# A change to a kernel

A Trainium2 kernel in Tile. Each change is traced through the code before it is run; then its result is given, and at the end why.

## The inputs

From the reference program:

~~~python
D_MODEL = 1024
BATCH = 1
SEQ = 1024
DEPTH = 1
HEAD_DIM = D_MODEL // 16
CONV_HEADS = 6
POOL_GROUPS = 4
SGU_HEADS = 6
CONV_W = CONV_HEADS * HEAD_DIM
POOL_W = POOL_GROUPS * HEAD_DIM
SGU_W = SGU_HEADS * HEAD_DIM
D_MIX = CONV_W + POOL_W + SGU_W
D_IN = 3 * CONV_W + POOL_W + 2 * SGU_W
CONV_K = 3
POOL_WINDOWS = (2, 4, 8, 16)
CHUNK = 128
N_EXPERTS = 32
N_GROUPS = 4
EXPERTS_PER_GROUP = N_EXPERTS // N_GROUPS
TOP_K = 2
D_FF = D_MODEL // 2
ROW_BLOCK = 128
ADA_CHUNKS = 6
DEEPNORM_ALPHA = (2 * DEPTH) ** 0.25
DEEPNORM_BETA = (8 * DEPTH) ** -0.25
LN_EPS = 1e-5
kernel_name = "hybrid_conv_pool_sgu_grouped_moe_deepnorm"
_drawn_inputs = setup_inputs
def setup_inputs(seed: int = 0) -> dict:
    key = jax.random.key(seed)
    ks = jax.random.split(key, 24)
    f32 = jnp.float32
    nrm = lambda k, shape, sc: jax.random.normal(k, shape, f32) * sc
    L, D = DEPTH, D_MODEL
    return {
        "x": nrm(ks[0], (BATCH, SEQ, D), 1.0),
        "c": nrm(ks[1], (BATCH, D), 1.0),
        "w_ada": nrm(ks[2], (L, D, ADA_CHUNKS * D), 0.5 * D ** -0.5),
        "b_ada": nrm(ks[3], (L, ADA_CHUNKS * D), 0.01),
        "w_in": nrm(ks[4], (L, D, D_IN), D ** -0.5),
        "conv_w": nrm(ks[5], (L, CONV_K, CONV_W), CONV_K ** -0.5),
        "conv_b": nrm(ks[6], (L, CONV_W), 0.01),
        "pool_w": nrm(ks[7], (L, POOL_GROUPS, HEAD_DIM, HEAD_DIM), HEAD_DIM ** -0.5),
        "pool_scale": 1.0 + nrm(ks[8], (L, POOL_W), 0.1),
        "sgu_ln_g": 1.0 + nrm(ks[9], (L, SGU_W), 0.01),
        "sgu_ln_b": nrm(ks[10], (L, SGU_W), 0.01),
        "sgu_w": nrm(ks[11], (L, SGU_HEADS, CHUNK, CHUNK), CHUNK ** -0.5),
        "sgu_b": 1.0 + nrm(ks[12], (L, SGU_HEADS, CHUNK), 0.01),
        "w_out": nrm(ks[13], (L, D_MIX, D), DEEPNORM_BETA * D_MIX ** -0.5),
        "ln1_g": 1.0 + nrm(ks[14], (L, D), 0.01),
        "ln1_b": nrm(ks[15], (L, D), 0.01),
        "w_router": nrm(ks[16], (D, N_EXPERTS), D ** -0.5),
        "b_router": nrm(ks[17], (N_EXPERTS,), 0.01),
        "w_gate": nrm(ks[18], (L, N_EXPERTS, D, D_FF), D ** -0.5),
        "w_up": nrm(ks[19], (L, N_EXPERTS, D, D_FF), D ** -0.5),
        "w_down": nrm(ks[20], (L, N_EXPERTS, D_FF, D), DEEPNORM_BETA * D_FF ** -0.5),
        "ln2_g": 1.0 + nrm(ks[21], (L, D), 0.01),
        "ln2_b": nrm(ks[22], (L, D), 0.01),
    }
def setup_inputs(seed=0):
    import zlib
    import numpy as np
    out = dict(_drawn_inputs(seed))
    spreads = {}
    factors = {'b_ada': 3.76,
     'conv_b': 23.793,
     'pool_scale': 6.601,
     'sgu_ln_g': 23.529,
     'sgu_ln_b': 37.513,
     'sgu_b': 25.058,
     'ln1_g': 4.267,
     'ln1_b': 4.443,
     'b_router': 5.821,
     'ln2_g': 170.983,
     'ln2_b': 172.814}
    for name, (base, spread) in spreads.items():
        noise = np.random.default_rng([zlib.crc32(name.encode()), seed]).standard_normal(out[name].shape)
        drawn = base * np.exp(spread * noise) if base else spread * noise
        out[name] = __import__('jax').numpy.asarray(drawn.astype(out[name].dtype))
    for name, factor in factors.items():
        out[name] = (out[name] * factor).astype(out[name].dtype)
    return out
~~~

## The kernel

This version passes the check below. Parts that the changes do not touch are left out, as marked.

~~~python
from contextlib import ExitStack
import concourse.bass as bass
import concourse.tile as tile
from concourse import mybir
from concourse._compat import with_exitstack
F32 = mybir.dt.float32
F32R = mybir.dt.float32r
BF = mybir.dt.bfloat16
I32 = mybir.dt.int32
U32 = mybir.dt.uint32
AF = mybir.ActivationFunctionType
OP = mybir.AluOpType
AX = mybir.AxisListType
PSUM = bass.MemoryType.PSUM
DRAM = bass.MemoryType.DRAM
P = 128
D = 1024
S = 1024
NT = S // P
KD = D // P
HD = 64
CW = 6 * HD
PW = 4 * HD
SW = 6 * HD
WINS = (2, 4, 8, 16)
NE = 32
NG = 4
EPG = NE // NG
FF = 512
KF = FF // P
ALPHA = 2.0 ** 0.25
EPS = 1e-5
NOTOK = 1 << 16
NOID = 2048
NR = 18
AHEAD, FADE = 8, 12
LAST = 2, 2, 3, 0
@with_exitstack
def hybrid_trunk(ctx: ExitStack, tc: tile.TileContext, x, c, w_ada, b_ada, w_in, conv_w, conv_b,
                 pool_w, pool_scale, sgu_ln_g, sgu_ln_b, sgu_w, sgu_b, w_out, ln1_g, ln1_b,
                 w_router, b_router, w_gate, w_up, w_down, ln2_g, ln2_b, out):
    nc = tc.nc
    x = x[0]
    out = out[0]
    w_ada, b_ada, w_in, conv_w, conv_b = w_ada[0], b_ada[0], w_in[0], conv_w[0], conv_b[0]
    pool_w, pool_scale, sgu_w, sgu_b = pool_w[0], pool_scale[0], sgu_w[0], sgu_b[0]
    w_out, w_gate, w_up, w_down = w_out[0], w_gate[0], w_up[0], w_down[0]
    const = ctx.enter_context(tc.tile_pool(name="const", bufs=1))
    rp = ctx.enter_context(tc.tile_pool(name="rp", bufs=NR))
    qp = ctx.enter_context(tc.tile_pool(name="qp", bufs=12))
    sm = ctx.enter_context(tc.tile_pool(name="sm", bufs=2))
    zps = ctx.enter_context(tc.tile_pool(name="zps", bufs=3, space=PSUM))
    tps = ctx.enter_context(tc.tile_pool(name="tps", bufs=2, space=PSUM))
    dram = ctx.enter_context(tc.tile_pool(name="dram", bufs=1, space=DRAM))
    ctx.enter_context(tc.manual_schedule())
    def rt(shape, name, dt=F32):
        return rp.tile(shape, dt, tag="r", name=name)
    def qt(shape, name, dt=F32):
        return qp.tile(shape, dt, tag="q", name=name)
    def small(shape, name, dt=F32, bufs=2):
        return sm.tile(shape, dt, name=name, tag=name, bufs=bufs)
    def zp(name):
        return zps.tile([P, 2, 512], F32, tag="z", name=name)
    def tp(name):
        return tps.tile([P, 512], F32, tag="t", name=name)
    def flat(ps):
        return ps.rearrange("p a b -> p (a b)")
    def bcast(v, n):
        return bass.AP(tensor=v.tensor, offset=v.offset, ap=[[0, P], [1, n]])
    crow = qt([KD, P], "crow")
    nc.scalar.dma_start(crow, c.rearrange("o (k p) -> (o k) p", p=P))
    rows = qt([30, P], "rows")
    def load_rows():
        for r0, v in ((0, b_ada[0:2 * D].rearrange("(b p) -> b p", p=P)), (16, conv_w.rearrange("j (b p) -> (j b) p", p=P)),
                      (25, conv_b.rearrange("(b p) -> b p", p=P)), (28, pool_scale.rearrange("(b p) -> b p", p=P))):
            nc.scalar.dma_start(rows[r0:r0 + v.shape[0]], v)
    load_rows()
    jp = qt([P, P], "jp", I32)
    nc.gpsimd.iota(jp, pattern=[[1, P]], base=0, channel_multiplier=-1)
    ident = const.tile([P, P], F32, name="ident")
    nc.vector.tensor_scalar(ident, jp, 0.0, None, op0=OP.is_equal)
    upper = const.tile([P, P], BF, name="upper")
    nc.vector.tensor_scalar(upper, jp, 0.0, None, op0=OP.is_ge)
    before = const.tile([P, P], BF, name="before")
    nc.vector.tensor_scalar(before, jp, 0.0, None, op0=OP.is_gt)
    ones = const.tile([P, P], F32, name="ones")
    nc.vector.memset(ones, 1.0)
    ones_b = const.tile([P, P], BF, name="ones_b")
    nc.vector.memset(ones_b, 1.0)
    tid = const.tile([P, NT], I32, name="tid")
    nc.gpsimd.iota(tid, pattern=[[P, NT]], base=0, channel_multiplier=1)
    eid = const.tile([P, NE], F32, name="eid")
    nc.gpsimd.iota(eid, pattern=[[1, NE]], base=0, channel_multiplier=0,
                   allow_small_or_imprecise_dtypes=True)
    gkey = const.tile([P, NG], F32, name="gkey")
    nc.gpsimd.iota(gkey, pattern=[[-1, NG]], base=NG, channel_multiplier=0,
                   allow_small_or_imprecise_dtypes=True)
    rcnt = const.tile([P, 2, 16], F32, name="rcnt")
    cnt = qt([P, 16], "cnt")
    nc.gpsimd.iota(cnt, pattern=[[1, 16]], base=1, channel_multiplier=0,
                   allow_small_or_imprecise_dtypes=True)
    for g, win in enumerate(WINS):
        h0 = HD * (g % 2)
        nc.vector.tensor_scalar(rcnt[h0:h0 + HD, g // 2], cnt[h0:h0 + HD], float(win), None, op0=OP.min)
    nc.vector.reciprocal(rcnt, rcnt)
    warm = const.tile([1, 1], F32, name="warm")
    eps = const.tile([P, 1], F32, name="eps")
    nc.vector.memset(eps, EPS)
    ct_ps = tp("ct_ps")
    nc.tensor.transpose(ct_ps[:, :KD], crow, ident[:KD, :KD])
    cact = const.tile([P, KD], F32, name="cact")
    nc.scalar.activation(cact, ct_ps[:, :KD], AF.Silu)
    par = const.tile([P, 30], F32, name="par")
    def turn_rows():
        ps = tp("pt_ps")
        nc.tensor.transpose(ps[:, :30], rows, ident[:30, :30])
        nc.vector.tensor_copy(par, ps[:, :30])
        nc.vector.tensor_scalar(par[:, KD:2 * KD], par[:, KD:2 * KD], 1.0, None, op0=OP.add)
    pw = const.tile([P, 2, P], F32, name="pw")
    nc.gpsimd.memset(pw, 0.0)
    wr = const.tile([P, KD, NE], F32, name="wr")
    br = const.tile([P, NE], F32, name="br")
    sgu = rt([P, 15, P], "sgu")
    wst, bs, lnv = sgu[:, 0:6], sgu[:, 6:9], sgu[:, 9:15].rearrange("p (i a) b -> p i (a b)", i=2)
    def load_params():
        sw_raw = qt([P, 6, P], "sw_raw")
        nc.sync.dma_start(sw_raw, sgu_w.rearrange("h t s -> t h s"))
        for g in range(4):
            h0 = HD * (g % 2)
            nc.sync.dma_start(pw[h0:h0 + HD, g // 2, h0:h0 + HD], pool_w[g])
        for h in range(2):
            nc.sync.dma_start(bs[h * HD:(h + 1) * HD],
# ... lines 133 to 137 left out
        nc.sync.dma_start(br, bcast(b_router, NE))
        return sw_raw
    def turn_ws(sw_raw, g):
        ps = tp("ws_ps")
        for j in range(3):
            nc.tensor.transpose(ps[:, j * P:(j + 1) * P], sw_raw[:, 3 * g + j], ident)
        nc.vector.tensor_mul(wst[:, 3 * g:3 * g + 3], ps[:, :3 * P].rearrange("p (h t) -> p h t", t=P),
                             upper[:, None, :].to_broadcast([P, 3, P]))
    table = dram.tile([S * NE, 2], I32, name="table")
    hrow = dram.tile([S, D], F32, name="hrow")
    acc_d = dram.tile([S, D], F32, name="acc_d")
    def clear_table():
        fill = qt([P, S * NE // P, 2], "fill", I32)
        nc.gpsimd.memset(fill[:, :, 0], NOTOK)
        nc.gpsimd.memset(fill[:, :, 1], 0)
        nc.gpsimd.dma_start(table.rearrange("(p j) w -> p (j w)", p=P), fill.rearrange("p j w -> p (j w)"))
    QC = D // 4
    cond = const.tile([P, 2, KD], F32, name="cond")
    xq, wq, ada_w = [], [], []
    def load_ada(g):
        for i in range(2):
            w = rt([P, 2, 4, QC], "ada_w")
            for h in range(2):
                c0 = h * D + g * QC
                nc.sync.dma_start(w[:, h], w_ada[4 * i * P:(4 * i + 4) * P, c0:c0 + QC].rearrange(
                    "(k p) c -> p k c", p=P))
            ada_w.append(w)
    def load_xq(g, half):
        if half == 0:
            xq.append(rt([P, 2, 4, QC], "x_q"))
        nc.sync.dma_start(xq[g][:, half], x[half * 512:half * 512 + 512, g * QC:(g + 1) * QC].rearrange(
            "(a p) c -> p a c", p=P))
    def load_wq(g):
        w = qt([P, 2, 3 * P], "w_q")
        nc.sync.dma_start(w, w_in[g * QC:(g + 1) * QC, V0:V0 + SW].rearrange("(k p) n -> p k n", p=P))
        wq.append(w)
    def make_cond(g):
        acc = qt([P, 2, QC], "acc0")
        for k in range(KD):
            w = ada_w[2 * g + k // 4][:, :, k % 4]
            if k == 0:
                nc.vector.tensor_scalar(acc, w, cact[:, 0:1], None, op0=OP.mult)
            else:
                nc.vector.scalar_tensor_tensor(acc, w, cact[:, k:k + 1], acc, op0=OP.mult, op1=OP.add)
            yield
        if g == 0:
            turn_rows()
        ps = tp("cs_ps")
        for h in range(2):
            for j in range(2):
                nc.tensor.transpose(ps[:, (2 * h + j) * P:(2 * h + j + 1) * P], acc[:, h, j * P:(j + 1) * P], ident)
        o = cond[:, :, 2 * g:2 * g + 2]
        nc.vector.tensor_reduce(o, ps.rearrange("p (h j q) -> p h j q", h=2, q=P), axis=AX.X, op=OP.add)
        nc.vector.tensor_add(o, o, par[:, 0:2 * KD].rearrange("p (h k) -> p h k", h=2)[:, :, 2 * g:2 * g + 2])
        yield
# ... lines 193 to 196 left out
    order += [("p", b, P0 + b * P) for b in range(2)] + [("u", b, U0 + b * P) for b in range(3)]
    nb = len(order)
    def load_in(i):
        w = qt([P, KD, P], "w_in")
        c0 = order[i][2]
        nc.sync.dma_start(w, w_in[:, c0:c0 + P].rearrange("(k p) n -> p k n", p=P))
        return w
    def split_in(w):
        wh = qt([P, KD, P], "w_hi", F32R)
        nc.scalar.activation(wh, w, AF.Copy)
        wl = qt([P, KD, P], "w_lo", F32R)
        nc.vector.tensor_sub(wl, w, wh.bitcast(F32))
        return wh, wl
    load_ada(0)
    load_xq(0, 0)
    load_wq(0)
    load_xq(0, 1)
    def load_quarter(g):
        load_ada(g)
        load_wq(g)
        load_xq(g, 0)
        load_xq(g, 1)
# ... lines 219 to 222 left out
    for i in range(4):
        hh.append(rt([P, 2, S], f"hh{i}", F32R))
        hl.append(rt([P, 2, S], f"hl{i}", F32R))
    def make_h(half, k):
        ps = tp("xt_ps")
        for j in range(4):
            nc.tensor.transpose(ps[:, j * P:(j + 1) * P], xq[k // 2][:, half, j, k % 2 * P:(k % 2 + 1) * P], ident)
        hf = qt([P, 512], "hf")
        nc.scalar.activation(hf, ps, AF.Identity, scale=cond[:, 1, k:k + 1], bias=cond[:, 0, k:k + 1])
        o = (slice(None), k % 2, slice(half * 512, half * 512 + 512))
        nc.scalar.activation(hh[k // 2][o], hf, AF.Copy)
        nc.gpsimd.tensor_tensor(hl[k // 2][o], hf, hh[k // 2][o].bitcast(F32), op=OP.subtract)
    def z_part(wh, wl, ps, k, h):
        rhh = hh[k // 2][:, k % 2, h * 512:(h + 1) * 512]
        rhl = hl[k // 2][:, k % 2, h * 512:(h + 1) * 512]
        nc.tensor.matmul(ps[:, h], wh, rhh, start=k == 0, stop=False)
        nc.tensor.matmul(ps[:, h], wh, rhl, start=False, stop=False)
        nc.tensor.matmul(ps[:, h], wl, rhh, start=False, stop=k == KD - 1)
    y = []
    def put_y(b, write):
        if not y:
            y.extend(rt([P, KD, 2 * P], f"y{i}") for i in range(4))
        for i in range(4):
            write(y[i][:, b], slice(2 * i * P, (2 * i + 2) * P))
    gc_sb, gb_sb, pool_in, mixed = {}, {}, {}, {}
    def conv(b, ps):
        pr = qt([P, S], "prod")
        nc.vector.tensor_mul(pr, ps, gc_sb[b])
        acc = qt([P, S], "conv")
        nc.scalar.activation(acc, pr, AF.Identity, scale=par[:, 22 + b:23 + b], bias=par[:, 25 + b:26 + b])
        for lag in (1, 2):
            q = 22 + b - 3 * lag
            nc.vector.scalar_tensor_tensor(acc[:, lag:], pr[:, :S - lag], par[:, q:q + 1], acc[:, lag:],
                                           op0=OP.mult, op1=OP.add)
        put_y(b, lambda o, sl: nc.vector.tensor_mul(o, acc[:, sl], gb_sb[b][:, sl]))
    def pool(b, ps):
        p0 = qt([P, S], "pool0")
        nc.scalar.activation(p0, ps, AF.Copy)
        means = qt([P, S], "poolm")
        cur, width = p0, 1
        while width < WINS[2 * b + 1]:
            nxt = qt([P, S], "poolw")
            nc.vector.tensor_add(nxt[:, width:], cur[:, width:], cur[:, :S - width])
            nc.scalar.activation(nxt[:, :width], cur[:, :width], AF.Copy)
            cur, width = nxt, 2 * width
            for g in (2 * b, 2 * b + 1):
                if WINS[g] == width:
                    sl = slice(HD * (g % 2), HD * (g % 2) + HD)
                    nc.vector.scalar_tensor_tensor(means[sl], cur[sl], 1.0 / width, p0[sl],
                                                   op0=OP.mult, op1=OP.subtract)
                    nc.vector.tensor_mul(means[sl, :width], cur[sl, :width], rcnt[sl, b, :width])
                    nc.vector.tensor_sub(means[sl, :width], means[sl, :width], p0[sl, :width])
        pool_in[b] = means
    def pool_mix(b):
        ps = zp("pm_ps")
        for h in range(2):
            nc.tensor.matmul(ps[:, h], pw[:, b], pool_in[b][:, h * 512:(h + 1) * 512], start=True, stop=True)
        put_y(3 + b, lambda o, sl: nc.scalar.activation(o, flat(ps)[:, sl], AF.Copy, scale=par[:, 28 + b:29 + b]))
    vt, vn = {}, []
    v_mv = const.tile([P, NT, 2], F32, name="v_mv")
    def v_turn(t):
        ps = tp("v_ps")[:, :SW]
        for b in range(3):
            nc.tensor.transpose(ps[:, b * P:(b + 1) * P], vt[b][:, t * P:(t + 1) * P], ident)
        if t % 4 == 0:
            vn.append(rt([P, 4, SW], f"vn{t // 4}"))
        st = small([P, 6], "v_st")
        nc.vector.bn_stats(st, ps)
        nc.vector.bn_aggr(v_mv[:, t], st)
        nc.scalar.activation(vn[t // 4][:, t % 4], ps, AF.Copy)
    def v_norm(g):
        r = v_mv[:, 4 * g:4 * g + 4, 1]
        nc.scalar.activation(r, r, AF.Sqrt, bias=eps)
        nc.vector.reciprocal(r, r)
        for j in range(4):
            o, mv = vn[g][:, j], v_mv[:, 4 * g + j]
            nc.vector.tensor_scalar(o, o, mv[:, 0:1], mv[:, 1:2], op0=OP.subtract, op1=OP.mult)
        for i, op in enumerate((OP.mult, OP.add)):
            nc.gpsimd.tensor_tensor(vn[g], vn[g], lnv[:, i:i + 1].to_broadcast([P, 4, SW]), op=op)
    def sgu_mix(j):
        ps = zp("mix_ps")
        for n in range(NT):
            for h in range(2):
                hd = 2 * j + h
                nc.tensor.matmul(ps[h * HD:(h + 1) * HD, n // 4, (n % 4) * P:(n % 4 + 1) * P],
                                 vn[n // 4][:, n % 4, hd * HD:(hd + 1) * HD], wst[:, hd], start=True, stop=True)
        mixed[j] = qt([P, S], "mix")
        nc.vector.tensor_add(mixed[j].rearrange("p (n t) -> p n t", t=P), flat(ps).rearrange("p (n t) -> p n t", t=P),
                             bs[:, j:j + 1, :].to_broadcast([P, NT, P]))
    g2row = const.tile([P, D], F32, name="g2row")
    later = {}
    def ada_rows(acc, i):
        ps = zp("ada_ps")
        for h in range(2):
            nc.tensor.matmul(ps[:, h], ones, acc[:, i * D + h * 512:i * D + (h + 1) * 512], start=True, stop=True)
        return flat(ps)
    def rest_of_ada():
        w = {}
        def load(i):
            if i < 2 * KD:
                j, k = 1 + i // KD, i % KD
                w[i] = rt([P, 2 * D], "ada_w")
                nc.sync.dma_start(w[i], w_ada[k * P:(k + 1) * P, j * 2 * D:(j + 1) * 2 * D])
        def begin(j):
            later[j] = rt([P, 2 * D], "ada_acc")
            nc.gpsimd.memset(later[j], 0.0)
            nc.gpsimd.dma_start(later[j][0:1], b_ada[None, j * 2 * D:(j + 1) * 2 * D])
        begin(1)
        load(0)
        load(1)
        yield
        for i in range(2 * KD):
            if i == KD:
                yield "rows"
                begin(2)
            a = later[1 + i // KD]
            nc.vector.scalar_tensor_tensor(a, w.pop(i), cact[:, i % KD:i % KD + 1], a, op0=OP.mult, op1=OP.add)
            load(i + 2)
            yield
    def rows_first():
        later["g1"] = qt([P, D], "g1row")
        nc.scalar.activation(later["g1"], ada_rows(later[1], 0), AF.Copy)
        later["sh2"] = qt([P, D], "sh2")
        nc.scalar.activation(later["sh2"], ada_rows(later[1], 1), AF.Copy)
    def load_ln1():
        ln1 = later["ln1"] = rt([P, 2, D], "ln1")
        nc.gpsimd.dma_start(ln1[:, 0], bcast(ln1_g[0], D))
        nc.gpsimd.dma_start(ln1[:, 1], bcast(ln1_b[0], D))
    def rows_second():
        ln1 = later["ln1"]
        mod = later["mod"] = rt([P, 2, D], "mod")
        ps = ada_rows(later[2], 0)
        for h in range(2):
            nc.vector.scalar_tensor_tensor(mod[:, h], ps, 1.0, ln1[:, h], op0=OP.add, op1=OP.mult)
        nc.gpsimd.tensor_tensor(mod[:, 1], mod[:, 1], later["sh2"], op=OP.add)
        nc.scalar.activation(g2row, ada_rows(later[2], 1), AF.Copy)
        nc.scalar.activation(ln1, ln1, AF.Copy, scale=ALPHA)
    def finish(i, ps):
        kind, b, _ = order[i]
        if kind in ("gc", "gb", "v"):
            t = qt([P, S], kind)
            nc.scalar.activation(t, flat(ps), AF.Copy)
            {"gc": gc_sb, "gb": gb_sb, "v": vt}[kind][b] = t
        elif kind == "xc":
            conv(b, flat(ps))
        elif kind == "p":
            pool(b, flat(ps))
        else:
            put_y(5 + b, lambda o, sl: nc.vector.tensor_mul(o, flat(ps)[:, sl], mixed[b][:, sl]))
    ysp = {}
    def split_y(t, k0=0, k1=KD):
        if k0 == 0:
            ysp[t] = qt([P, KD, P], "y_hi", F32R), qt([P, KD, P], "y_lo", F32R)
        hi, lo = (v[:, k0:k1] for v in ysp[t])
        v = y[t // 2][:, k0:k1, t % 2 * P:(t % 2 + 1) * P]
        nc.scalar.activation(hi, v, AF.Copy)
        nc.vector.tensor_sub(lo, v, hi.bitcast(F32))
    woh, wol, wo_raw = [], [], []
    def load_wo(i):
        h, k = divmod(i, 4)
        w = qt([P, 2, 512], "wo_raw")
        nc.sync.dma_start(w, w_out[2 * k * P:(2 * k + 2) * P, h * 512:(h + 1) * 512].rearrange("(k p) n -> p k n", p=P))
        nc.gpsimd.tensor_tensor(w, w, later["g1"][:, None, h * 512:(h + 1) * 512].to_broadcast([P, 2, 512]), op=OP.mult)
        wo_raw.append(w)
    def split_wo(i):
        if i % 2 == 0:
            woh.append(rt([P, 4, 512], "woh", F32R))
            wol.append(rt([P, 4, 512], "wol", F32R))
        sl = slice(i % 2 * 2, i % 2 * 2 + 2)
        nc.scalar.activation(woh[-1][:, sl], wo_raw[i], AF.Copy)
        nc.vector.tensor_sub(wol[-1][:, sl], wo_raw[i], woh[-1][:, sl].bitcast(F32))
    zs3 = [zp("z_ps") for _ in range(3)]
    steps = [(h, k) for g in range(4) for h in range(2) for k in (2 * g, 2 * g + 1)]
    wq_split = {}
    def split_wq(g):
        hi, lo = qt([P, 2, 3 * P], "wq_hi", F32R), qt([P, 2, 3 * P], "wq_lo", F32R)
        nc.scalar.activation(hi, wq[g], AF.Copy)
        nc.vector.tensor_sub(lo, wq[g], hi.bitcast(F32))
        wq_split[g] = hi, lo
    def first_blocks(s):
        h, k = steps[s]
        hi, lo = wq_split[k // 2]
        for i in range(3):
            z_part(hi[:, k % 2, i * P:(i + 1) * P], lo[:, k % 2, i * P:(i + 1) * P], zs3[i], k, h)
    ada_steps = rest_of_ada()
    for _ in make_cond(0):
        pass
    load_quarter(3)
    split_wq(0)
    ahead = make_cond(1)
    for s in range(16):
        g, j = divmod(s, 4)
        make_h(*steps[s])
        for _ in range(2):
            next(ahead, None)
        if s:
            first_blocks(s - 1)
        if j == 2:
            for _ in ahead:
                pass
            if g < 3:
                split_wq(g + 1)
            if g < 2:
                ahead = make_cond(g + 2)
    raw[3] = load_in(3)
    raw[4] = load_in(4)
    first_blocks(15)
    sw_raw = load_params()
    next(ada_steps)
    split[3] = split_in(raw.pop(3))
    for i in range(3):
        finish(i, zs3[i])
    split[4] = split_in(raw.pop(4))
    raw[5] = load_in(5)
    clear_table()
    between = {(3, k): [lambda t=k: v_turn(t)] for k in range(KD)}
    between[4, 1] = [lambda: turn_ws(sw_raw, 0)]
    between[4, 4] = [lambda: turn_ws(sw_raw, 1)]
    for b in range(2):
        between[nb - 3 + b, 3] = [lambda b=b: pool_mix(b)]
    between[nb - 2, 5] = [rows_second]
    for k in range(6):
        between.setdefault((nb - 1, k | 1), []).append(lambda k=k: split_wo(k))
    between[nb - 1, 5].append(lambda: split_y(0, 0, KD - 1))
    rows_due = None
    for i in range(3, nb):
        kind, b, _ = order[i]
        if i + 3 < nb:
            raw[i + 3] = load_in(i + 3)
        if i >= nb - 2:
            for k in range(4):
                load_wo(4 * (i - nb + 2) + k)
        if i == nb - 4:
            load_ln1()
        if kind == "u":
            sgu_mix(b)
        ps = zp("z_ps")
        for k in range(KD):
            for h in range(2):
                z_part(split[i][0][:, k], split[i][1][:, k], ps, k, h)
            for f in between.get((i, k), ()):
                f()
        del split[i]
        finish(i, ps)
        if i + 2 < nb:
            split[i + 2] = split_in(raw.pop(i + 2))
        if i in (3, 4):
            v_norm(i - 3)
        if rows_due == i:
            rows_first()
        for _ in range(2):
            if rows_due is None or i > rows_due:
                if next(ada_steps, None) == "rows":
                    rows_due = i + 1
                    break
    split_y(0, KD - 1, KD)
    for k in range(6, KD):
        split_wo(k)
    xres = {}
    def load_x(i):
        xres[i] = rt([P, 2, D], "x_res")
        nc.sync.dma_start(xres[i], x[2 * i * P:(2 * i + 2) * P].rearrange("(a p) d -> p a d", p=P))
    FIXED, DOUBLE = 4, 6
    perm = const.tile([P, NE], I32, name="perm")
    place_of = {}
    def expert(n):
        if n not in place_of:
            place_of[n] = bass.ds(nc.sync.value_load(perm[0:1, n:n + 1], min_val=0, max_val=NE - 1), 1)
        return place_of[n]
    chunks = []
    for n in range(NE + 1):
        if n < NE:
            chunks += [(w_gate, n, 0), (w_up, n, 0), (w_gate, n, 1), (w_up, n, 1)]
        if n:
            chunks += [(w_down, n - 1, 0), (w_down, n - 1, 1)]
    loaded = []
    over = {}
    def any_chunk(w, h, parts):
        t = parts[0]
        a = w.shape[1] // P // 2
        nc.gpsimd.indirect_dma_start(
            out=t, out_offset=None, in_=w.rearrange("e (p h a) n -> (e p h) (a n)", p=P, h=2, a=a),
            in_offset=bass.IndirectOffsetOnAxis(ap=over["w"][:, h:h + 1], axis=0))
        return split_tile(*parts)
    def load_chunk(queue=nc.sync):
        i = len(loaded)
        if i == len(chunks):
            return
        w, n, h = chunks[i]
        at = w[n:n + 1] if n < FIXED else w[expert(n)]
        t = rt([P, 2048], "w_raw")
        ld = queue.dma_start(t, at.rearrange("o (p a) n -> p (o a n)", p=P)[:, h * 2048:(h + 1) * 2048])
        if flow.gone:
            tc.add_manual_dep(ld.ins, flow.last.ins.name, mybir.DependencyInfo(
                mybir.DependencyClass.Sync, mybir.DependencyReason.DATA), reason="a short queue of loads")
        loaded.append(t)
    def split_tile(w, wh=None, wl=None, later=False):
        if wh is None:
            wh = rt([P, 2048], "wh", F32R)
        nc.scalar.activation(wh, w, AF.Copy)
        if wl is None:
            wl = rt([P, 2048], "wl", F32R)
        def rest():
            nc.vector.tensor_sub(wl, w, wh.bitcast(F32))
        if later:
            return (wh, wl), rest
        rest()
        return wh, wl
    hrows, hts, bases = {}, {}, {}
    def project(t, ps, steps):
        hi, lo = ysp[t]
        for k, h in steps:
            wh, wl = (w[2 * h + k // 4][:, k % 4] for w in (woh, wol))
            nc.tensor.matmul(ps[:, h], hi[:, k], wh, start=k == 0, stop=False)
            nc.tensor.matmul(ps[:, h], hi[:, k], wl, start=False, stop=False)
            nc.tensor.matmul(ps[:, h], lo[:, k], wh, start=False, stop=k == KD - 1)
    def residual(t, ps):
        z = qt([P, D], "z1")
        st = small([P, 2, 6], "n1_st")
        for h in range(2):
            o = slice(h * 512, (h + 1) * 512)
            nc.vector.scalar_tensor_tensor(z[:, o], xres[t // 2][:, t % 2, o], ALPHA, ps[:, h], op0=OP.mult, op1=OP.add)
            nc.vector.bn_stats(st[:, h], z[:, o])
        mv = small([P, 2], "n1_mv")
        nc.vector.bn_aggr(mv, st)
        rs = small([P, 2], "n1_rs")
        nc.scalar.activation(rs[:, 0:1], mv[:, 1:2], AF.Sqrt, bias=eps)
        mod = later["mod"]
        h = qt([P, KD, P], "h2")
        nc.vector.scalar_tensor_tensor(h.rearrange("q k p -> q p k"), z.rearrange("q (p k) -> q p k", k=KD), mv[:, 0:1],
                                       mod[:, 0].rearrange("q (p k) -> q p k", k=KD), op0=OP.subtract, op1=OP.mult)
        nc.vector.reciprocal(rs[:, 0:1], rs[:, 0:1])
        for g in range(2):
            o = h[:, 4 * g:4 * g + 4].rearrange("q k p -> q p k")
            nc.vector.scalar_tensor_tensor(o, o, rs[:, 0:1], mod[:, 1].rearrange("q (p k) -> q p k", k=KD)[
                :, :, 4 * g:4 * g + 4], op0=OP.mult, op1=OP.add)
        hrows[t] = h
        nc.gpsimd.dma_start(hrow[t * P:(t + 1) * P], h.rearrange("q k p -> q (k p)"))
        nc.vector.scalar_tensor_tensor(rs[:, 1:2], mv[:, 0:1], -1.0, rs[:, 0:1], op0=OP.mult, op1=OP.mult)
        bases[t] = z, rs
    def load_table(func):
        nc.scalar.activation(warm, eps[0:1], func)
    def norm_base(t):
        z, rs = bases[t]
        nc.scalar.activation(z, z, AF.Identity, scale=rs[:, 0:1], bias=rs[:, 1:2])
    def store_base(t):
        (xn, _), ln1 = bases.pop(t), later["ln1"]
        nc.gpsimd.tensor_tensor(xn, xn, ln1[:, 0], op=OP.mult)
        nc.gpsimd.tensor_tensor(xn, xn, ln1[:, 1], op=OP.add)
        nc.gpsimd.dma_start(acc_d[t * P:(t + 1) * P], xn)
    seen = const.tile([P, NE], BF, name="seen")
    nc.gpsimd.memset(seen, 0.0)
    spacer = const.tile([1, 1], F32, name="spacer")
    picks, places, logits, scatters = {}, {}, {}, []
    ids = const.tile([P, NE], I32, name="ids")
    tabf = const.tile([P, NE], F32, name="tabf")
    nc.gpsimd.memset(tabf, float(NOID))
    slot = const.tile([P, P], BF, name="slot")
    nc.gpsimd.iota(slot, pattern=[[1, P]], base=0, channel_multiplier=0, allow_small_or_imprecise_dtypes=True)
    tpart = const.tile([P, NT, 2], F32, name="tpart")
    nc.gpsimd.iota(tpart[:, :, 0], pattern=[[0, NT]], base=-P, channel_multiplier=1,
                   allow_small_or_imprecise_dtypes=True)
    nc.gpsimd.iota(tpart[:, :, 1], pattern=[[P, NT]], base=P - NOID, channel_multiplier=0,
                   allow_small_or_imprecise_dtypes=True)
    GROUPS = [(0, 1), (2, 3), (4, 5), (6, 7)]
    GROUP_OF = {t: g for g in GROUPS for t in g}
    def route_turn(t):
        h = hrows.pop(t)
        ht = qt([P, KD, P], "h2t")
        for g in range(2):
            ps = tp("h2t_ps")
            for j in range(4):
                nc.tensor.transpose(ps[:, j * P:(j + 1) * P], h[:, 4 * g + j], ident)
            nc.scalar.activation(ht[:, 4 * g:4 * g + 4], ps.rearrange("p (a b) -> p a b", b=P), AF.Copy)
        hts[t] = ht
    def route_logits(t):
        ht = hts.pop(t)
        ps = tp("lg_ps")[:, :NE]
        for k in range(KD):
            nc.tensor.matmul(ps, ht[:, k], wr[:, k], start=k == 0, stop=k == KD - 1)
        g = GROUP_OF[t]
        if t == g[0]:
            logits[g] = small([P, 2, NE], "lg", bufs=1)
        nc.vector.tensor_add(logits[g][:, t - g[0]], ps, br)
    def route_pick(g):
# ... lines 608 to 610 left out
        def wide(v, k):
            return v.to_broadcast([P, n, k])
        nc.vector.tensor_reduce(m[:, 0], lg, axis=AX.X, op=OP.max)
        nc.vector.tensor_tensor(lg, lg, wide(m[:, 0][:, :, None], NE), op=OP.subtract)
# ... lines 615 to 617 left out
        nc.vector.tensor_copy(pay[:, :n, :, 0], tid[:, g[0]:g[0] + n, None].to_broadcast([P, n, 2]))
        nc.vector.tensor_reduce(m[:, 1], pr, axis=AX.X, op=OP.add)
        nc.vector.reciprocal(m[:, 1], m[:, 1])
        nc.vector.tensor_tensor(pr, pr, wide(m[:, 1][:, :, None], NE), op=OP.mult)
# ... lines 622 to 657 left out
    def route_place(g):
        n = len(g)
        oh, ef, mask, pay, who = picks.pop(g)
        ps = tp("pos_ps")[:, :2 * NE].rearrange("p (n e) -> p n e", e=NE)[:, :n]
        for j in range(n):
            earlier = [mask[:, i] for i in range(j)] + ([seen] if g[0] else [])
            nc.tensor.matmul(ps[:, j], before, mask[:, j], start=True, stop=not earlier)
            for i, e in enumerate(earlier):
                nc.tensor.matmul(ps[:, j], ones_b, e, start=False, stop=i == len(earlier) - 1)
        nc.vector.tensor_tensor(oh, oh, ps[:, :, None, :].to_broadcast([P, n, 2, NE]), op=OP.mult)
        pos = small([P, 2, 2], "r_pos")[:, :n]
        nc.vector.tensor_reduce(pos, oh, axis=AX.X, op=OP.add)
        di = small([P, 2, 2], "r_di", I32)[:, :n]
        nc.vector.scalar_tensor_tensor(di, pos, float(NE), ef, op0=OP.mult, op1=OP.add)
        at = small([P, 4, P], "r_at", BF, bufs=1)
        for i in range(2 * n):
# ... lines 674 to 677 left out
    def route_list(g):
        n = len(g)
        at, who = places[g][2:]
        ps = tp("tab_ps")[:, :NE]
        for i in range(4 * n):
            nc.tensor.matmul(ps, at[:, i // 2], who[:, i // 4, i // 2 % 2, i % 2], start=i == 0, stop=i == 4 * n - 1)
        if g[-1] < NT - 1:
            nc.vector.tensor_add(tabf, tabf, ps)
        else:
            nc.vector.tensor_add(ids, tabf, ps)
    def route_store(g):
        n = len(g)
        di, pay = places.pop(g)[:2]
        for j in range(n):
            for q in range(2):
                nc.gpsimd.memset(spacer, 0.0)
                st = nc.gpsimd.indirect_dma_start(
                    out=table, out_offset=bass.IndirectOffsetOnAxis(ap=di[:, j, q:q + 1], axis=0),
                    in_=pay[:, j, q], in_offset=None)
                for o in scatters:
                    tc.declare_no_dep(st.ins, o.ins, reason="slots of other assignments")
                scatters.append(st)
    class Flow:
        split, gone, others, lead, last = 0, 0, 0, 2, None
    flow, ready = Flow(), []
    def slots_used():
        return len(loaded) + flow.split - 2 * flow.gone + flow.others
    def take(later=False):
        w = split_tile(loaded[flow.split], later=later)
        flow.split += 1
        return w
    def fill(reserve, queue=nc.sync):
        while (len(loaded) < len(chunks) and slots_used() + reserve < NR and
               len(loaded) - flow.gone < max(AHEAD, NR - len(loaded) // FADE)):
            load_chunk(queue)
    def part_gone(last):
        flow.last = last
        flow.gone += 1
        ready.pop(0)
        while flow.split < len(chunks) and flow.split - flow.gone < flow.lead and slots_used() + 1 < NR:
            ready.append(take())
        fill(max(1, 5 - (flow.split - flow.gone)))
    load_x(0)
    load_x(1)
    for t in range(NT):
        ps = zp("o_ps")
        ks = [(k, h) for h in range(2) for k in range(KD)]
        project(t, ps, ks[:2])
# ... lines 726 to 753 left out
        if t == NT - 1:
            flow.others = 3
            first = [take(True)]
            fill(3)
            xg = [qt([P, D], f"xg{i}") for i in range(3)]
# ... lines 759 to 778 left out
    load_table(AF.Silu)
    first.append(take(True))
    route_place(GROUPS[-1])
    route_list(GROUPS[-1])
    left = const.tile([P, 2, NE], F32, name="left")
    trips = const.tile([P, NE], F32, name="trips")
    trip_i = const.tile([P, 1], I32, name="trip_i")
    rowbase = const.tile([P, 3], F32, name="rowbase")
    nc.gpsimd.iota(rowbase[:, 0:2], pattern=[[1, 2]], base=0, channel_multiplier=2,
                   allow_small_or_imprecise_dtypes=True)
    nc.gpsimd.iota(rowbase[:, 2:3], pattern=[[0, 1]], base=0, channel_multiplier=NE,
                   allow_small_or_imprecise_dtypes=True)
    ids2 = const.tile([P, NE], I32, name="ids2")
    wts = const.tile([P, NE], F32, name="wts")
    def count_over():
        ps = tp("cnt_ps")[:, :NE]
        nc.tensor.matmul(ps, ones_b, seen, start=True, stop=True)
        nc.vector.tensor_scalar(left[:, 0], ps, float(-P), None, op0=OP.add)
        nc.vector.memset(left[:, 1], 1.0)
    def most_left(first=False):
# ... lines 799 to 812 left out
        nc.vector.scalar_tensor_tensor(scr, left[:, 1], 1.0, oh, op0=OP.mult, op1=OP.mult, accum_out=ef[:, 1:2])
        nc.vector.scalar_tensor_tensor(left[:, 0], oh, float(-P), left[:, 0], op0=OP.mult, op1=OP.add)
        nc.vector.tensor_add(left[:, 1], left[:, 1], oh)
        at = small([P, 1], "o_at")
        nc.vector.scalar_tensor_tensor(at, ef[:, 1:2], float(P * NE), ef[:, 0:1], op0=OP.mult, op1=OP.add)
        ti = small([P, 1], "o_ti", I32)
        nc.vector.tensor_add(ti, at, rowbase[:, 2:3])
# ... lines 820 to 822 left out
        over["t"] = tb
        return ef, oh
    def swap(ef, oh):
        d = small([P, 2], "o_d")
        nc.vector.tensor_scalar(d[:, 0:1], ef[:, 0:1], -1.0, float(DOUBLE), op0=OP.mult, op1=OP.add)
        nc.vector.scalar_tensor_tensor(perm, oh, d[:, 0:1], eid, op0=OP.mult, op1=OP.add)
        nc.vector.tensor_copy(perm[:, DOUBLE:DOUBLE + 1], ef[:, 0:1])
        scr = small([P, NE], "o_scr", bufs=1)
        idf = small([P, NE], "o_idf", bufs=1)
        nc.vector.tensor_copy(idf, ids)
        nc.vector.scalar_tensor_tensor(scr, idf, 1.0, oh, op0=OP.mult, op1=OP.mult, accum_out=d[:, 0:1])
        nc.vector.tensor_sub(d[:, 1:2], idf[:, DOUBLE:DOUBLE + 1], d[:, 0:1])
        nc.vector.scalar_tensor_tensor(ids2, oh, d[:, 1:2], idf, op0=OP.mult, op1=OP.add)
        nc.vector.tensor_copy(ids2[:, DOUBLE:DOUBLE + 1], d[:, 0:1])
    def swap_weights(oh):
        d = small([P, 1], "o_dw")
        scr = small([P, NE], "o_scr", bufs=1)
        raw = tab.bitcast(F32)[:, :, 1]
        nc.vector.scalar_tensor_tensor(scr, raw, 1.0, oh, op0=OP.mult, op1=OP.mult, accum_out=d)
        nc.vector.tensor_scalar(wts, oh, -1.0, 1.0, op0=OP.mult, op1=OP.add)
        nc.vector.tensor_mul(wts, wts, raw)
        nc.vector.scalar_tensor_tensor(wts, oh, raw[:, DOUBLE:DOUBLE + 1], wts, op0=OP.mult, op1=OP.add)
        nc.vector.tensor_copy(wts[:, DOUBLE:DOUBLE + 1], d)
    def count_trips():
        nc.vector.tensor_scalar(trips, left[:, 0], 0.0, None, op0=OP.is_gt)
        for m in range(1, S // P - 1):
            nc.vector.scalar_tensor_tensor(trips, left[:, 0], float(m * P), trips, op0=OP.is_gt, op1=OP.add)
        tot = small([P, 1], "o_tot")
        nc.vector.tensor_reduce(tot, trips, axis=AX.X, op=OP.add)
        nc.vector.tensor_copy(trip_i, tot)
    def weight_rows(ef):
        at = small([P, 1], "o_at")
        nc.vector.tensor_scalar(at, ef[:, 0:1], float(2 * P), None, op0=OP.mult)
        wi = small([P, 2], "o_wi", I32)
        nc.vector.tensor_scalar(wi, rowbase[:, 0:2], at, None, op0=OP.add)
        over["w"] = wi
    bound = S - 1
    seq = [(n, i) for n in range(NE) for i in range(2 if n == DOUBLE else 1)]
    def slots(b):
        n, i = b
        return over["t"][:, 0:1] if i else (ids if n < FIXED else ids2)[:, n:n + 1]
    def weights(b):
        n, i = b
        return over["t"].bitcast(F32)[:, 1:2] if i else wts[:, n:n + 1]
    def gather(idx, dst):
        nc.gpsimd.indirect_dma_start(
            out=dst, out_offset=None, in_=hrow, in_offset=bass.IndirectOffsetOnAxis(ap=idx, axis=0),
            bounds_check=bound, oob_is_err=False)
    xs, hs = {}, {}
    def turn_part(e, src, g):
        if g == 0:
            xs[e] = qt([P, KD, P], "x_hi", F32R), qt([P, KD, P], "x_lo", F32R)
        hi, lo = xs[e]
        ps = tp("xg_ps")
        for j in range(4):
            nc.tensor.transpose(ps[:, j * P:(j + 1) * P], src[:, (4 * g + j) * P:(4 * g + j + 1) * P], ident)
        o = hi[:, 4 * g:4 * g + 4].rearrange("p a b -> p (a b)")
        nc.scalar.activation(o, ps, AF.Copy)
        nc.vector.tensor_sub(lo[:, 4 * g:4 * g + 4].rearrange("p a b -> p (a b)"), ps, o.bitcast(F32))
    def gate_up_part(e, ps, k, m, part):
        hi, lo = xs[e]
        wh, wl = part
        for k in range(k, k + 4):
            o = slice((k % 4) * 512, (k % 4 + 1) * 512)
            nc.tensor.matmul(ps[:, m], hi[:, k], wh[:, o], start=k == 0, stop=False)
            nc.tensor.matmul(ps[:, m], hi[:, k], wl[:, o], start=False, stop=False)
            last = nc.tensor.matmul(ps[:, m], lo[:, k], wh[:, o], start=False, stop=k == KD - 1)
        return last
    GU_ORDER = ((0, 0), (0, 1), (4, 0), (4, 1))
    def swiglu(e, ps):
        gh = qt([P, 2, FF], "m_gh")
        g, h = gh[:, 0], gh[:, 1].rearrange("q (k p) -> q k p", k=KF)
        nc.scalar.activation(g, ps[:, 0], AF.Silu)
        nc.vector.tensor_mul(h.rearrange("q k p -> q p k"), g.rearrange("q (p k) -> q p k", k=KF),
                             ps[:, 1].rearrange("q (p k) -> q p k", k=KF))
        hs[e] = h
    def turn_h(e):
        h = hs.pop(e)
        ps = tp("mh_ps")
        for j in range(KF):
            nc.tensor.transpose(ps[:, j * P:(j + 1) * P], h[:, j], ident)
        hl_ = qt([P, 2, KF, P], "m_hl", F32R)
        hi, lo = hl_[:, 0], hl_[:, 1]
        nc.scalar.activation(hi.rearrange("p a b -> p (a b)"), ps, AF.Copy)
        nc.vector.tensor_sub(lo.rearrange("p a b -> p (a b)"), ps, hi.rearrange("p a b -> p (a b)").bitcast(F32))
        return hi, lo
    def down_part(hl_, ps, i, part):
        hi, lo = hl_
        wh, wl = part
        for k in (2 * i, 2 * i + 1):
            for h in range(2):
                o = slice((k % 2) * D + h * 512, (k % 2) * D + h * 512 + 512)
                nc.tensor.matmul(ps[:, h], hi[:, k], wh[:, o], start=k == 0, stop=False)
                nc.tensor.matmul(ps[:, h], hi[:, k], wl[:, o], start=False, stop=False)
                last = nc.tensor.matmul(ps[:, h], lo[:, k], wh[:, o], start=False, stop=k == KF - 1)
        return last
    def give(ps, wgt, idx):
        o = qt([P, D], "m_o")
        nc.vector.scalar_tensor_tensor(o, flat(ps), wgt, g2row, op0=OP.mult, op1=OP.mult)
        nc.gpsimd.indirect_dma_start(
            out=acc_d, out_offset=bass.IndirectOffsetOnAxis(ap=idx, axis=0), in_=o, in_offset=None,
            bounds_check=bound, oob_is_err=False, compute_op=OP.add)
    sent = [0]
    ln2 = []
    def load_ln2():
        ln2.append(rt([P, 2, D], "ln2"))
        nc.sync.dma_start(ln2[0][:, 0], bcast(ln2_g[0], D))
        nc.sync.dma_start(ln2[0][:, 1], bcast(ln2_b[0], D))
    def gather_to(q):
        while sent[0] < min(q, len(seq)):
            gather(slots(seq[sent[0]]), xg[sent[0] % 3])
            sent[0] += 1
    def turn_blocks(n, g):
        for b in seq:
            if b[0] == n:
                turn_part(b, xg[seq.index(b) % 3], g)
# ... lines 939 to 946 left out
    tab = const.tile([P, NE, 2], I32, name="tab")
# ... lines 948 to 952 left out
    for n in range(NE):
# ... lines 954 to 956 left out
        ps = [zp("gu_ps") for _ in now]
        def gate_up(i):
            for b, p in zip(now, ps):
                last = gate_up_part(b, p, *GU_ORDER[i], ready[0])
            if i == 3:
                for b, p in zip(now, ps):
                    swiglu(b, p)
            part_gone(last)
        def down(blocks, turned, between=None):
            po = [zp("d_ps") for _ in blocks]
            for i in range(2):
                for p, v in zip(po, turned):
                    last = down_part(v, p, i, ready[0])
                if i == 0 and between:
                    between()
                part_gone(last)
            for b, p in zip(blocks, po):
                give(p, weights(b), slots(b))
# ... lines 975 to 1006 left out
        ps = zp("gu_ps")
# ... lines 1008 to 1021 left out
    mv2 = const.tile([P, NT, 2], F32, name="mv2")
    def first_stats(t):
        z, mv = zt[t // 2][:, t % 2], mv2[:, t]
        st = small([P, 2, 6], "n2_st")
        for h in range(2):
            nc.vector.bn_stats(st[:, h], z[:, h * 512:(h + 1) * 512])
        nc.vector.bn_aggr(mv, st)
        nc.vector.tensor_scalar(mv[:, 0:1], mv[:, 0:1], -1.0, None, op0=OP.mult)
        nc.scalar.activation(mv[:, 1:2], mv[:, 1:2], AF.Sqrt, bias=eps)
    def mean(t):
        scr = qt([P, D], "scr")
        nc.scalar.activation(scr, zt[t // 2][:, t % 2], AF.Copy, scale=-1.0 / D, accum_out=mv2[:, t, 0:1])
    def deviation(t):
        mv = mv2[:, t]
        scr = qt([P, D], "scr")
        nc.scalar.activation(scr, zt[t // 2][:, t % 2], AF.Square, bias=mv[:, 0:1], accum_out=mv[:, 1:2])
        nc.scalar.activation(mv[:, 1:2], mv[:, 1:2], AF.Sqrt, bias=eps, scale=1.0 / D)
    def affine(t):
        z, mv = zt[t // 2][:, t % 2], mv2[:, t]
        nc.vector.reciprocal(mv[:, 1:2], mv[:, 1:2])
        nc.vector.scalar_tensor_tensor(z, z, mv[:, 0:1], ln2[:, 0], op0=OP.add, op1=OP.mult)
        w = D // 2 if t == NT - 1 else D
        for o in range(0, D, w):
            sl = slice(o, o + w)
            nc.vector.scalar_tensor_tensor(z[:, sl], z[:, sl], mv[:, 1:2], ln2[:, 1, sl], op0=OP.mult, op1=OP.add)
            nc.sync.dma_start(out[t * P:(t + 1) * P, sl], z[:, sl])
# ... lines 1048 to 1055 left out
_INS = ["x", "c", "w_ada", "b_ada", "w_in", "conv_w", "conv_b", "pool_w", "pool_scale", "sgu_ln_g", "sgu_ln_b",
        "sgu_w", "sgu_b", "w_out", "ln1_g", "ln1_b", "w_router", "b_router", "w_gate", "w_up", "w_down",
        "ln2_g", "ln2_b"]
def kernel(**inputs):
# ... lines 1060 to 1064 left out
    for name in _INS:
        a = _np.ascontiguousarray(inputs[name])
        arrays[f"in_{name}_dram"] = a
        args[name] = nc.dram_tensor(f"in_{name}_dram", a.shape, mybir.dt.from_np(a.dtype), kind="ExternalInput").ap()
    out = nc.dram_tensor("out_0_dram", (1, S, D), F32, kind="ExternalOutput").ap()
# ... lines 1070 to 1074 left out
~~~

## The check

Each version is built for the chip and then run in the instruction-level simulator with its race detector on. The run must end, and the outputs must be finite and agree with the reference within bounds. A version can fail by a data race, a semaphore race, a deadlock, NaN or inf, wrong values, a read of memory that it has not written, or a refusal by the build. The simulator fills memory that was never written with NaN and refuses most reads of bytes that still belong to an earlier tile. Tile gives a tile its slot at its first write; tiles of one tag take their slots in the order in which the code first writes them, while other ready work may be reordered; a deadlock over slots is found when the kernel is built.

## Change 1, to the kernel above

~~~diff
--- before.py
+++ after.py
@@ -83,8 +83,8 @@
     nc.vector.tensor_scalar(upper, jp, 0.0, None, op0=OP.is_ge)
     before = const.tile([P, P], BF, name="before")
     nc.vector.tensor_scalar(before, jp, 0.0, None, op0=OP.is_gt)
-    ones = const.tile([P, P], F32, name="ones")
-    nc.vector.memset(ones, 1.0)
+    ones = const.tile([P, P], F32R, name="ones")
+    nc.vector.tensor_scalar(ones, jp, 0.0, 1.0, op0=OP.mult, op1=OP.add)
     ones_b = const.tile([P, P], BF, name="ones_b")
     nc.vector.memset(ones_b, 1.0)
     tid = const.tile([P, NT], I32, name="tid")
@@ -311,11 +311,23 @@
                              bs[:, j:j + 1, :].to_broadcast([P, NT, P]))
     g2row = const.tile([P, D], F32, name="g2row")
     later = {}
-    def ada_rows(acc, i):
-        ps = zp("ada_ps")
-        for h in range(2):
-            nc.tensor.matmul(ps[:, h], ones, acc[:, i * D + h * 512:i * D + (h + 1) * 512], start=True, stop=True)
-        return flat(ps)
+    def ada_rows(j, i, use):
+        parts, ps = [], []
+        def split_half(h):
+            if h == 0:
+                parts.append(rt([P, 2, 2, 512], "ada_hl", F32R))
+            hi, lo = (parts[0][:, h, q] for q in range(2))
+            a = later[j][:, i * D + h * 512:i * D + (h + 1) * 512]
+            nc.scalar.activation(hi, a, AF.Copy)
+            nc.vector.tensor_sub(lo, a, hi.bitcast(F32))
+        def sums(h):
+            if h == 0:
+                ps.append(zp("ada_ps"))
+            for q in range(2):
+                nc.tensor.matmul(ps[0][:, h], ones, parts[0][:, h, q], start=q == 0, stop=q == 1)
+            if h == 1:
+                use(flat(ps[0]))
+        return [lambda h=h, f=f: f(h) for h in range(2) for f in (split_half, sums)]
     def rest_of_ada():
         w = {}
         def load(i):
@@ -339,24 +351,24 @@
             nc.vector.scalar_tensor_tensor(a, w.pop(i), cact[:, i % KD:i % KD + 1], a, op0=OP.mult, op1=OP.add)
             load(i + 2)
             yield
-    def rows_first():
-        later["g1"] = qt([P, D], "g1row")
-        nc.scalar.activation(later["g1"], ada_rows(later[1], 0), AF.Copy)
-        later["sh2"] = qt([P, D], "sh2")
-        nc.scalar.activation(later["sh2"], ada_rows(later[1], 1), AF.Copy)
+    def row(name):
+        def use(ps):
+            later[name] = qt([P, D], name)
+            nc.scalar.activation(later[name], ps, AF.Copy)
+        return use
     def load_ln1():
         ln1 = later["ln1"] = rt([P, 2, D], "ln1")
         nc.gpsimd.dma_start(ln1[:, 0], bcast(ln1_g[0], D))
         nc.gpsimd.dma_start(ln1[:, 1], bcast(ln1_b[0], D))
-    def rows_second():
+    def modulation(ps):
         ln1 = later["ln1"]
         mod = later["mod"] = rt([P, 2, D], "mod")
-        ps = ada_rows(later[2], 0)
         for h in range(2):
             nc.vector.scalar_tensor_tensor(mod[:, h], ps, 1.0, ln1[:, h], op0=OP.add, op1=OP.mult)
         nc.gpsimd.tensor_tensor(mod[:, 1], mod[:, 1], later["sh2"], op=OP.add)
-        nc.scalar.activation(g2row, ada_rows(later[2], 1), AF.Copy)
         nc.scalar.activation(ln1, ln1, AF.Copy, scale=ALPHA)
+    def gate2(ps):
+        nc.scalar.activation(g2row, ps, AF.Copy)
     def finish(i, ps):
         kind, b, _ = order[i]
         if kind in ("gc", "gb", "v"):
@@ -440,7 +452,8 @@
     between[4, 4] = [lambda: turn_ws(sw_raw, 1)]
     for b in range(2):
         between[nb - 3 + b, 3] = [lambda b=b: pool_mix(b)]
-    between[nb - 2, 5] = [rows_second]
+    for k, f in enumerate(ada_rows(2, 0, modulation) + ada_rows(2, 1, gate2)):
+        between.setdefault((nb - 2, k), []).append(f)
     for k in range(6):
         between.setdefault((nb - 1, k | 1), []).append(lambda k=k: split_wo(k))
     between[nb - 1, 5].append(lambda: split_y(0, 0, KD - 1))
@@ -469,7 +482,8 @@
         if i in (3, 4):
             v_norm(i - 3)
         if rows_due == i:
-            rows_first()
+            for k, f in enumerate(ada_rows(1, 0, row("g1")) + ada_rows(1, 1, row("sh2"))):
+                between.setdefault((i + 1, k), []).append(f)
         for _ in range(2):
             if rows_due is None or i > rows_due:
                 if next(ada_steps, None) == "rows":
~~~

### Trace

1. Hunks, in order.
   - `ones` becomes `F32R`, written by a vector `tensor_scalar` from `jp` instead of a memset.
   - `ada_rows(acc, i)` becomes `ada_rows(j, i, use)`, returning four closures: `split_half` and `sums` for each h. It allocates a new tile `ada_hl` of tag "r" (pool `rp`, 18 slots), shape [P, 2, 2, 512], and `ada_ps` of tag "z" (3 slots of 2 banks).
   - `rows_first` and `rows_second` become the callbacks `row(name)`, `modulation` and `gate2`.
   - `between[nb - 2, 5] = [rows_second]` becomes eight entries at (nb-2, 0..7).
   - At `rows_due == i`, the immediate call becomes eight entries at (i+1, 0..7).

2. `ones`. `jp` holds p-dependent integers between -127 and 127, written by the iota. Times 0.0 plus 1.0 gives exactly 1.0 in every element. The read of `jp` sits beside `upper` and `before`, which read the same bytes. The visible matmul use is in `sums`, where both operands are F32R, the same pairing as `z_part`. The values are right.

3. Arithmetic of the split. `hi` is the rounded copy of the accumulator part and `lo` is `a` minus `hi` read as F32. The two matmuls with `start=q == 0, stop=q == 1` add ones·hi + ones·lo into `ps[0][:, h]`, one bank of 512 fp32. Each h has its own bank and group, so no group clears another's bits. `parts[0][:, h, q]` is [P, 512]: the shapes agree. Closure variables h and f are bound by defaults, and `use` runs only after h == 1, when both banks are filled.

4. Size of the new tile: 2·2·512·4 = 8192 bytes per partition, equal to `hh` ([P, 2, S], 8192). Tag "r" does not grow in bytes. The remaining question is the number of slots.

5. Timing of the ada steps. The call before the loop does `begin(1)`, `load(0)`, `load(1)`. The loop starts at i = 3 and takes two steps per trip: steps 0,1 at i=3; 2,3 at i=4; 4,5 at i=5; 6,7 at i=6. Step 6 runs `load(8)` and step 7 runs `load(9)`, both below 2·KD = 16, so both are real tiles. At i = 7 the generator yields "rows", giving `rows_due = 8` and a break. At i = 8 the condition `i > rows_due` is false, so no step runs. The old code ran `rows_first()` there. The new code only fills `between[9, k]`.

6. Tiles of tag "r" live at (9, 0), where `split_half(0)` first writes `ada_hl`:
   - `hh0..3`, `hl0..3`: 8, read by `z_part` up to i = nb-1.
   - `sgu`: 1, since `wst` and `bs` are read by `sgu_mix` at the "u" blocks.
   - `vn0`, `vn4//4`: 2, made in `v_turn` at i = 3, read by `sgu_mix`.
   - `later[1]`: 1, read by `split_half` itself through (9, 6).
   - `w[8]`, `w[9]`: 2, read by steps 8 and 9, after block 9.
   - `y0..y3`: 4, if the first `put_y` came before block 9; read by `split_y` at the end.
   With `y` the sum is 18 = NR; without it, 14.

7. Is `y` allocated by then? The first part of `order` is left out. `between[nb - 3 + b, 3]` and the printed "p" and "u" additions fix the tail (2 p, 3 u). The three "v" blocks come first, because `finish` of the first three fills `vt` for `v_turn` at i = 3. Between them lie the gc, gb and xc blocks: nine with CW = 6·64 = 384 = 3·P, so indices 3 to 11 and nb = 17. The first `put_y` could fall at i = 9 or later only if all six gc and gb blocks preceded all xc blocks.

8. That arrangement can be tested on tag "q" (12 slots) in the passing code. At block 9 it would hold gc 3, gb 3, `g1row`, `sh2`, `split[9]` 2, `split[10]` 2, `raw[11]` and `raw[12]`: 14 live tiles. The gc and gb tiles wait for conv blocks not yet run, and `g1row` waits for `load_wo` at i = 15. Even after `del split[9]` there would be 12, leaving none for `prod` and `conv`. That would not build, and the version before the change passes. So at least one xc block lies at index 8 or lower, and its `finish` wrote all four `y` tiles before block 9.

9. So all 18 slots are held at (9, 0). Was the old code within the count? Yes: `rows_first` at i = 8 finished the last reads of `later[1]`, and only at i = 9 did `begin(2)` take a "r" tile, replacing it: 15 + `later[2]` + 2 loads = 18. There was no spare slot.

10. Could another holder release its slot early? `w[8]` is read by `scalar_tensor_tensor(a, w.pop(i), ...)` with `a = later[2]`, and `later[2]` is a "r" tile whose first write (`begin(2)`) comes after `ada_hl` in the code. First writes within a tag keep code order, so that read cannot move ahead. The same holds for `w[9]`. `later[1]` needs its halves for i = 0 copied into `ada_hl` and its later halves into the second `ada_hl`, which comes later still. `hh` and `hl`, `sgu`, `vn` and `y` have their last readers at blocks 14 to 16 or after the loop, where `mod` and `woh` (also "r") come too. Every holder waits on work placed behind the blocked write: a cycle with no exit.

11. The other places. At (nb-2, 0..7), `later[2]` is complete: steps 8 to 15 take i = 9 to 12. The loads are gone by then, so `ada_hl` there has room: 8+1+2+4 + `later[2]` + `ln1` = 17, then `ada_hl` 18. `modulation` at (15, 3) first writes `mod` after `sums` reads the first `ada_hl`, but that tile is freed by its last matmuls, so `mod` takes the slot. The second `ada_hl` at (15, 4) would then be a nineteenth: the 17 above plus `mod` is 18, with `later[2]` and `ln1` both still read afterwards. `later[2]` is needed by `split_half` for i = 1, so this is a second place with the same shortage. PSUM tag "z" at block 15 holds `z_ps`, `ada_ps` and `pm_ps`, three at most, which fits.

12. Weighing. The arithmetic, dtypes and PSUM groups are sound. The slot shortage for `ada_hl` at block 9 is met on every schedule, since it follows from the tile counts together with the cycle of step 10, and it comes before any numerical result. The forecast is that the build finds a deadlock over slots of tag "r".

Verdict before the run: it deadlocks (chance of passing: 4 in 100).

### Result

The version deadlocked.

~~~text
DeadlockException: Deadlock detected!
Tile ada_hl_1086 (needed by I-1087, InstActivation from kernel.py::321) is waiting for a slot of tag 'r' of pool 'rp' (bufs=18); all of that tag's slots are held by ada_acc_572, ada_w_950, ada_w_953, hh0_160, hh1_162, hh2_164, hh3_166, hl0_161, hl1_163, hl2_165, hl3_167, sgu_122, vn0_612, vn1_669, y0_874, y1_875, y2_876, y3_877.
If the tiles on a line above must be live at the same time, raise bufs= for their tag or give some of them another tag.
  line 1084, in kernel: with tile.TileContext(nc) as tc:
~~~

## Trying a fix

Steps 6 and 9 found this: the eighteen listed holders include `ada_acc_572`, `ada_w_950` and `ada_w_953`, leaving `ada_hl_1086` nothing. Postponing `load(9)` supplies the missing slot. Step 11's second shortage needs `gate2` before `modulation`, so `mod` comes after both `ada_hl` tiles.

~~~diff
--- before.py
+++ after.py
@@ -348,7 +348,9 @@
                 yield "rows"
                 begin(2)
+                load(KD + 1)
             a = later[1 + i // KD]
             nc.vector.scalar_tensor_tensor(a, w.pop(i), cact[:, i % KD:i % KD + 1], a, op0=OP.mult, op1=OP.add)
-            load(i + 2)
+            if i != KD - 1:
+                load(i + 2)
             yield
     def row(name):
@@ -453,5 +455,5 @@
     for b in range(2):
         between[nb - 3 + b, 3] = [lambda b=b: pool_mix(b)]
-    for k, f in enumerate(ada_rows(2, 0, modulation) + ada_rows(2, 1, gate2)):
+    for k, f in enumerate(ada_rows(2, 1, gate2) + ada_rows(2, 0, modulation)):
         between.setdefault((nb - 2, k), []).append(f)
     for k in range(6):
~~~

At block 9, 17 holders leave one slot, used by the two `ada_hl` tiles in turn; afterwards `later[2]` and `w[9]` bring the count back to 18. At block 15 the same turn-taking precedes `mod`. Counts reach 18 without excess. Remaining risks are the tight "q" and PSUM counts and an unseen fault in the `F32R` sums; the arithmetic supports a pass. Chance of passing: 87 in 100.

The patched version passed the check.

The pass agrees with both counts of the try: the two `ada_hl` tiles of each place take one slot in turn. The patch cures the fault for the check; it was not run on a chip. One prefetch comes later, as `load(9)` now follows `begin(2)`. Neither the later load nor the swap of `gate2` and `modulation` was tested alone. Block 9 follows from the printed loop, but the number 15 for `nb - 2` rests on the left-out part of `order`.

## Why change 1 failed

The rule is in the message and in the check's text: a tile waits for a free slot of its tag, and first writes within a tag keep code order. So a holder whose last read waits on a later first write cannot make room.

Before the change, `rows_first()` copied straight from PSUM into `q` tiles and took no `r` slot, so the full prefetch just fitted.

On a chip. The build stops while the instructions are being ordered, so no program exists and nothing reaches a chip.

On a chip. The build stops while the instructions are being ordered, so no program exists and nothing reaches a chip.

The trace in hindsight. Steps 5, 6, 9 and 10 decided it. One slip: step 6 writes "`vn0`, `vn4//4`"; the second tile is `vn1`, and its count of 2 stands. Steps 7 and 8 inferred past the left-out part of `order` that `y` exists by block 9; the message settles this, since `y0` to `y3` are listed. Step 8's "That would not build" was not proved: it did not rule out that the matmuls of block 10, which need no new `q` tile, free `split[10]` before `prod` is written. The second shortage in step 11, at (15, 4), holds on recount, but no run showed it, as the build stopped earlier; the patched version avoids it by first writing `mod` after both `ada_hl` tiles.

To carry over. When a change adds a tile to a shared tag, or delays the last read of one, list that tag's live tiles at the new tile's first write, prefetched loads included. If they fill every slot, check that some holder's last read does not wait on a later first write of the same tag or on other work that must follow the new tile's write.
